# A change to a kernel

A Trainium2 kernel in Tile for eight cores. Each change is traced through the code before it is run; then its result is given, and at the end why.

## The inputs

From the reference program:

~~~python
D_MODEL = 1024
BATCH = 1
SEQ = 1024
DEPTH = 2
N_MIXERS = 2
N_A_LAYERS = (DEPTH + 1) // 2
N_B_LAYERS = DEPTH // 2
A_HEADS = 16
A_HEAD_DIM = 64
A_WIDTH = A_HEADS * A_HEAD_DIM
DILATION_PAIRS = ((128, 1), (512, 4), (2048, 16))
N_DIL = len(DILATION_PAIRS)
A_QBLOCK = 128
A_IN_COLS = N_DIL * 3 * A_WIDTH + A_WIDTH
SSM_INNER = 2 * D_MODEL
SSM_HEAD_DIM = 64
SSM_HEADS = SSM_INNER // SSM_HEAD_DIM
SSM_STATE = 128
SSM_GROUPS = 4
SSM_CONV = 5
SSM_CHUNK = 128
SSM_CONV_DIM = SSM_INNER + 2 * SSM_GROUPS * SSM_STATE
SSM_IN_COLS = SSM_INNER + SSM_CONV_DIM + 2 * SSM_HEADS
DEEPNORM_ALPHA = (2 * DEPTH) ** 0.25
DEEPNORM_BETA = (8 * DEPTH) ** -0.25
LN_EPS = 1e-5
RMS_EPS = 1e-5
kernel_name = "hybrid_dilated_attn_ssd_encoder"
_drawn_inputs = setup_float32
def setup_float32(seed: int = 0) -> dict:
    key = jax.random.key(0)
    ks = jax.random.split(key, 20)
    f32 = jnp.float32
    nrm = lambda k, shape, scale: jax.random.normal(k, shape, f32) * scale
    x = jax.random.normal(ks[0], (BATCH, SEQ, D_MODEL), f32)
    c = jax.random.normal(ks[1], (BATCH, D_MODEL), f32)
    ada_w = nrm(ks[2], (DEPTH, D_MODEL, 3 * D_MODEL), D_MODEL ** -0.5)
    ada_b = nrm(ks[3], (DEPTH, 3 * D_MODEL), 0.02)
    ln_g = 1.0 + nrm(ks[4], (DEPTH, D_MODEL), 0.02)
    ln_b = nrm(ks[5], (DEPTH, D_MODEL), 0.02)
    a_w_in = nrm(ks[6], (N_A_LAYERS, D_MODEL, A_IN_COLS), D_MODEL ** -0.5)
    a_w_out = nrm(ks[7], (N_A_LAYERS, A_WIDTH, D_MODEL), DEEPNORM_BETA * A_WIDTH ** -0.5)
    b_w_in = nrm(ks[8], (N_B_LAYERS, D_MODEL, SSM_IN_COLS), D_MODEL ** -0.5)
    b_conv_w = nrm(ks[9], (N_B_LAYERS, SSM_CONV, SSM_CONV_DIM), SSM_CONV ** -0.5)
    b_conv_b = nrm(ks[10], (N_B_LAYERS, SSM_CONV_DIM), 0.02)
    dt0 = jnp.exp(jax.random.uniform(ks[11], (N_B_LAYERS, 2, SSM_HEADS), f32,
                                     math.log(1e-3), math.log(1e-1)))
    b_dt_bias = dt0 + jnp.log(-jnp.expm1(-dt0))
    b_a_log = jnp.log(jax.random.uniform(ks[12], (N_B_LAYERS, 2, SSM_HEADS), f32, 1.0, 16.0))
    b_d = 1.0 + nrm(ks[13], (N_B_LAYERS, SSM_HEADS), 0.02)
    b_norm_w = 1.0 + nrm(ks[14], (N_B_LAYERS, SSM_INNER), 0.02)
    b_w_out = nrm(ks[15], (N_B_LAYERS, SSM_INNER, D_MODEL), DEEPNORM_BETA * SSM_INNER ** -0.5)
    return {"x": x, "c": c, "ada_w": ada_w, "ada_b": ada_b, "ln_g": ln_g, "ln_b": ln_b,
            "a_w_in": a_w_in, "a_w_out": a_w_out,
            "b_w_in": b_w_in, "b_conv_w": b_conv_w, "b_conv_b": b_conv_b,
            "b_dt_bias": b_dt_bias, "b_a_log": b_a_log, "b_d": b_d,
            "b_norm_w": b_norm_w, "b_w_out": b_w_out}
def setup_float32(seed=0):
    import zlib
    import numpy as np
    out = dict(_drawn_inputs(seed))
    spreads = {}
    factors = {'ada_b': 4.64, 'b_conv_b': 8.0, 'b_d': 8.0, 'b_norm_w': 8.0}
    for name, (base, spread) in spreads.items():
        noise = np.random.default_rng([zlib.crc32(name.encode()), seed]).standard_normal(out[name].shape)
        drawn = base * np.exp(spread * noise) if base else spread * noise
        out[name] = __import__('jax').numpy.asarray(drawn.astype(out[name].dtype))
    for name, factor in factors.items():
        out[name] = (out[name] * factor).astype(out[name].dtype)
    return out
def setup_inputs():
    return {k: jnp.asarray(v).astype(jnp.bfloat16) for k, v in setup_float32(0).items()}
~~~

## The kernel

This version passes the check below. Parts that the changes do not touch are left out, as marked.

~~~python
import numpy as np
import ml_dtypes
import concourse.bass as bass
from concourse import mybir
from concourse.replica_groups import get_cc_xor_peer_info
AF = mybir.ActivationFunctionType
ALU = mybir.AluOpType
AX = mybir.AxisListType
BF = mybir.dt.bfloat16
F32 = mybir.dt.float32
ALL = ("core_a", "core_b", "hbm")
GROUPS = [list(range(8))]
ALPHA = 4.0 ** 0.25
NEG = -1.0e30
def input_shard_spec():
    return {
        "ada_w": (None, None, ALL),
        "ada_b": (None, ALL),
        "b_norm_w": (None, ALL),
        "b_d": (None, ALL),
        "b_dt_bias": (None, None, ALL),
        "b_a_log": (None, None, ALL),
    }
# ... lines 24 to 44 left out
class _InOrder:
    def __init__(self, tc, eng):
        self.tc, self.eng = tc, eng
    def __getattr__(self, name):
        fn = getattr(self.eng, name)
        def call(*a, **k):
            r = fn(*a, **k)
            self.tc.keep_in_program_order(r)
            return r
        return call
def kernel(tc, ins, outs):
    nc = tc.nc
    VP, SP_, PP = _InOrder(tc, nc.vector), _InOrder(tc, nc.scalar), _InOrder(tc, nc.tensor)
# ... lines 58 to 63 left out
    V, S, PE, GP = nc.vector, nc.scalar, nc.tensor, nc.gpsimd
    with tc.sbuf_pool(name="persist", bufs=1) as pp, tc.tile_pool(name="dram", bufs=1, space=bass.MemoryType.DRAM) as dram:
# ... lines 66 to 69 left out
        masks = pp.tile([128, 5, 128], BF, name="masks")
        ident = masks[:, 0, :]
        m_le, m_ge, m_gt, m_lt = (masks[:, i, :] for i in (1, 2, 3, 4))
        prow = pp.tile([16, 128], BF, name="prow")
        prow2 = pp.tile([18, 128], BF, name="prow2")
        woa = pp.tile([128, 8, 1024], BF, name="woa")
        wob = pp.tile([128, 16, 1024], BF, name="wob")
        wz = pp.tile([128, 8, 264], BF, name="wz")
        wx = pp.tile([128, 8, 512], BF, name="wx")
        xown = pp.tile([128, 1024], BF, name="xown")
        g0b = pp.tile([128, 1024], BF, name="g0b")
        b0b = pp.tile([128, 1024], BF, name="b0b")
        par = pp.tile([128, 32], F32, name="par")
        modc = pp.tile([128, 2, 24], F32, name="modc")
        sm8 = pp.tile([128, 24], F32, name="sm8")
        diag = pp.tile([128, 20, 128], BF, name="diag")
        cvp = pp.tile([128, 24], F32, name="cvp")
        DI = pp.tile([128, 4, 128], BF, name="DI")
        G1 = pp.tile([128, 8], F32, name="G1")
        B1 = pp.tile([128, 8], F32, name="B1")
        ones = pp.tile([128, 128], BF, name="ones")
        crow = pp.tile([24, 128], BF, name="crow")
        smb = pp.tile([128, 20], BF, name="smb")
        nrm = pp.tile([128, 1024], BF, name="nrm")
        grow = pp.tile([128, 2, 1024], BF, name="grow")
        h1T = [pp.tile([128, 2, 128], BF, name=f"h1T{i}") for i in range(4)]
        def rsqrt(dst, src, pool, nm):
            mh = pool.tile([128, 1], F32, name=nm)
            V.memset(mh[:], -0.5)
            GP.tensor_tensor(out=dst, in0=src, in1=mh[:], op=ALU.pow)
        with tc.sbuf_pool(name="phA", bufs=1) as pa, tc.psum_pool(name="psg", bufs=4) as psg:
            hT = pa.tile([128, 8, 1024], BF, name="hT")
            qh = [pa.tile([128, 3, 1024], BF, name=f"q{h}") for h in range(2)]
            kh = [pa.tile([128, 3, 1024], BF, name=f"k{h}") for h in range(2)]
            wA = pa.tile([128, 8, 10, 128], BF, name="wA")
            adaw1 = pa.tile([128, 8, 384], BF, name="adaw1")
            biasT = pa.tile([128, 2, 640], BF, name="biasT")
            slp = pa.tile([128, 6], F32, name="slp")
            early_cm = tc.sbuf_pool(name="early", bufs=1)
            pe_ = early_cm.__enter__()
            adaw0 = pe_.tile([128, 8, 384], BF, name="adaw0")
            xs = pe_.tile([128, 8, 1024], BF, name="xs")
            dists = pe_.tile([128, 384], BF, name="dists")
            def ld(out, in_):
                tc.keep_in_program_order(nc.sync.dma_start(out=out, in_=in_))
# ... lines 115 to 120 left out
            warm = pa.tile([128, 1], F32, name="warm")
# ... lines 122 to 127 left out
            epsc = pa.tile([128, 1], F32, name="epsc")
            V.memset(epsc[:], 1e-5)
            aI = pa.tile([128, 2, 128], BF, name="aI")
# ... lines 131 to 135 left out
            pt = ps1.tile([128, 64], BF, name="ip")
            PE.transpose(pt[:, 0:14], prow[0:14, :], masks[0:14, 0, 0:14])
            V.tensor_copy(out=par[:, 0:14], in_=pt[:, 0:14])
            cth = pa.tile([128, 8], F32, name="cth")
            S.activation(out=cth[:], in_=par[:, 0:8], func=AF.Tanh, scale=0.5)
            cnd2 = pa.tile([128, 8], F32, name="cnd2")
            V.scalar_tensor_tensor(out=cnd2[:], in0=cth[:], scalar=1.0, in1=par[:, 0:8], op0=ALU.add, op1=ALU.mult)
            cnd = pa.tile([128, 8], BF, name="cnd")
            V.tensor_scalar(out=cnd[:], in0=cnd2[:], scalar1=0.5, scalar2=None, op0=ALU.mult)
            def mod(l, adw, after=None):
                mps = ps1.tile([128, 4], F32, name="ip")
# ... lines 147 to 150 left out
                mloc = pa.tile([128, 3], F32, name=f"mloc{l}")
                V.tensor_tensor(out=mloc[:], in0=mps[:, 0:3], in1=par[:, 8 + 3 * l:11 + 3 * l], op=ALU.add)
                mall = pa.tile([128, 8, 3], F32, name=f"mall{l}")
                with tc.collective(replica_groups=GROUPS, shared_outs=[mall[:]], sems=1) as cc:
                    inc = cc.remote_dma_broadcast_einops(mall[:], mloc[:], remote_sem=cc.sems[0], repeat="R p f -> S p R f")
                    if after is not None:
                        with tc.issue_after(cc.last_trigger.ins):
                            after(mloc)
                    cc.wait_inc(cc.sems[0], inc, acquire=[mall[:]])
                (V if l else VP).tensor_copy(out=modc[:, l, :], in_=mall[:].rearrange("p a b -> p (a b)"))
                (V if l else VP).tensor_scalar(out=modc[:, l, 8:16], in0=modc[:, l, 8:16], scalar1=1.0, scalar2=None, op0=ALU.add)
                return mall
            def hold(mloc):
                GP.tensor_copy(out=wA[:, 0, :, 0:1], in_=mloc[:, 0:1].unsqueeze(1).broadcast_to((128, 10, 1)))
                for g in (1, 2):
                    for h in range(2):
                        GP.memset(qh[h][64 - 64 * h:128 - 64 * h, g, :], 0.0)
                        GP.memset(kh[h][64 - 64 * h:128 - 64 * h, g, :], 0.0)
                for h in range(2):
                    GP.memset(kh[h][64 - 64 * h:65 - 64 * h, :, :], 1.0)
            def hold1(mloc):
                GP.tensor_copy(out=woa[:, 0, 0:1], in_=mloc[:, 0:1])
                GP.tensor_copy(out=wob[:, :, 0:1], in_=mloc[:, 0:1].unsqueeze(1).broadcast_to((128, 16, 1)))
# ... lines 174 to 176 left out
            def load_w(b):
                ld(wA[:, :, b, :], wAv[:, :, bass.ds(pid * 128 + b * 1024, 128)])
# ... lines 179 to 200 left out
            for k in range(8):
                tps[k] = (psg if k % 2 == 0 else ps1).tile([128, 8, 128], BF, name="g" if k % 2 == 0 else "ip")
                for t in range(8):
                    PE.transpose(tps[k][:, t, :], xs[:, t, k * 128:(k + 1) * 128], ident)
            def hT_half(k, hf):
                cs = slice(hf * 512, (hf + 1) * 512)
                src = tps[k][:].rearrange("p a b -> p (a b)")[:, cs]
                if k in (0, 1, 3, 4, 6):
                    VP.tensor_scalar(out=hT[:, k, cs], in0=src, scalar1=modc[:, 0, 8 + k:9 + k], scalar2=modc[:, 0, k:k + 1], op0=ALU.mult, op1=ALU.add)
                else:
                    SP_.activation(out=hT[:, k, cs], in_=src, func=AF.Identity, scale=modc[:, 0, 8 + k:9 + k], bias=modc[:, 0, k:k + 1])
# ... lines 212 to 223 left out
            vw = pl.tile([128, 3, 8, 256], BF, name="vw")
            mrow = pl.tile([65, 3, 1024], BF, name="mrow")
            GP.memset(vw[:, :, :, 64:192], 2.0)
            GP.memset(mrow[:], 0.0)
            def proj_half(b, hf):
                ip = ps1.tile([128, 512], F32, name="ip")
                for n, k in enumerate((1, 2, 0, 5, 3, 7, 4, 6)):
                    PE.matmul(ip[:], lhsT=wA[:, k, b, :], rhs=hT[:, k, hf * 512:(hf + 1) * 512], start=(n == 0), stop=(n == 7))
                return ip
            BANKS1 = [[[0, 7], [1, 2], [3, 4], [5, 6]], [[0, 1], [2, 3], [4, 5], [6, 7]], [[0, 1, 2, 3], [4, 5, 6, 7]]]
            BANKS2 = [[[4, 5], [0, 1], [2, 3], [6, 7]], BANKS1[1], BANKS1[2]]
            def tile_rows(ap, g, t):
                if g == 0:
                    return ap[:, t * 128:(t + 1) * 128]
                if g == 1:
                    r, b = divmod(t, 2)
                    return ap.rearrange("p (i r) -> p r i", r=4)[:, r, b * 128:(b + 1) * 128]
                return ap.rearrange("p (i r) -> p r i", r=8)[:, t, :]
            def win(g, t):
                if g == 0:
                    lo, hi = max(0, 128 * t - 64), min(1024, 128 * t + 192)
                    return lo, hi, lo - (128 * t - 64)
                if g == 1:
                    b = t % 2
                    lo, hi = (0, 192) if b == 0 else (64, 256)
                    return lo, hi, lo - (128 * b - 64)
                return 0, 128, 0
            def win_cols(ap, g, t):
                lo, hi, _ = win(g, t)
                if g == 0:
                    return ap[:, lo:hi]
                if g == 1:
                    return ap.rearrange("p (i r) -> p r i", r=4)[:, t // 2, lo:hi]
                return ap.rearrange("p (i r) -> p r i", r=8)[:, t, :]
            def score(g, tl, h, stat, mov, bias=True):
                bk = psg.tile([128, 512], F32, name="g")
                rng, o = [], 0
                for t in tl:
                    lo, hi, off = win(g, t)
                    rng.append((o, o + hi - lo, (0, 256, 512)[g] + off))
                    o += hi - lo
                if not bias:
                    pass
                elif len({(b - a, f) for a, b, f in rng}) == 1:
                    W, f = rng[0][1], rng[0][2]
                    PE.matmul(bk[:, 0:o].rearrange("p (a b) -> p a b", a=len(tl)), lhsT=ident,
                              rhs=biasT[:, h, f:f + W].unsqueeze(1).broadcast_to((128, len(tl), W)),
                              start=True, stop=False, skip_group_check=True)
                else:
                    for a, b, f in rng:
                        PE.matmul(bk[:, a:b], lhsT=ident, rhs=biasT[:, h, f:f + b - a], start=(a == 0), stop=False, skip_group_check=True)
                for (a, b, _), t in zip(rng, tl):
                    PE.matmul(bk[:, a:b], lhsT=tile_rows(stat, g, t), rhs=win_cols(mov, g, t), start=(not bias and a == 0), stop=(t == tl[-1]), skip_group_check=True)
                return bk, rng, o
            mt = pl.tile([128, 2, 3, 8], F32, name="mt")
            mtb = pl.tile([128, 48], BF, name="mtb")
            def max_bank(g, tl):
                for h in range(2):
                    bk, rng, o = score(g, tl, h, qh[h][:, g, :], kh[h][:, g, :], False)
                    for (a, b, f), t in zip(rng, tl):
                        junk = pl.tile([128, 256], BF, name="junk", bufs=2)
                        V.tensor_tensor_reduce(out=junk[:, 0:b - a], in0=bk[:, a:b], in1=biasT[:, h, f:f + b - a], scale=1.0, scalar=-3.0e38,
                                               op0=ALU.add, op1=ALU.max, accum_out=mt[:, h, g, t:t + 1])
            def qk_half(g, qi, hf):
                ip = proj_half(3 * g + qi, hf)
                cs = slice(hf * 512, (hf + 1) * 512)
                if qi == 0:
                    S.activation(out=qh[0][0:64, g, cs], in_=ip[0:64, :], func=AF.Copy, scale=0.125)
                    S.activation(out=qh[1][64:128, g, cs], in_=ip[64:128, :], func=AF.Copy, scale=0.125)
                else:
                    S.activation(out=kh[0][0:64, g, cs], in_=ip[0:64, :], func=AF.Copy)
                    V.tensor_copy(out=kh[1][64:128, g, cs], in_=ip[64:128, :])
            def v_quad(g, t0):
                ip = ps1.tile([128, 512], F32, name="ip")
                for ti in range(4):
                    for k in range(8):
                        PE.matmul(ip[:, ti * 128:(ti + 1) * 128], lhsT=tile_rows(hT[:, k, :], g, t0 + ti), rhs=wA[:, k, 3 * g + 2, :],
                                  start=(k == 0), stop=(k == 7))
                src = ip[:].rearrange("p (t h d) -> p t h d", t=4, h=2)
                S.activation(out=vw[:, g, t0:t0 + 4, 0:64], in_=src[:, :, 0, :], func=AF.Copy)
                S.activation(out=vw[:, g, t0:t0 + 4, 192:256], in_=src[:, :, 1, :], func=AF.Copy)
            gcol = pl.tile([128, 2, 8], BF, name="gcol")
            g16 = pl.tile([16, 128], BF, name="g16")
            gdr = dram.tile([16, 128], BF, name="gdr")
# ... lines 308 to 311 left out
            for g in range(2):
                for i_ in range(4):
                    qk_half(g + 1, *halves[i_])
                    max_bank(g, BANKS1[g][i_])
                    if g == 0 and i_ == 1:
                        mall1 = mod(1, adaw1, hold1)
                        ld(woa[:], ins["a_w_out"][0].rearrange("(k p) e -> p k e", p=128))
# ... lines 319 to 321 left out
                    if g == 1 and i_ == 2:
                        GP.tensor_copy(out=gcol[:, 0, :], in_=modc[:, 0, 16:24])
                        GP.tensor_copy(out=gcol[:, 1, :], in_=mall1[:].rearrange("p a b -> p (a b)")[:, 16:24])
                        gt = psg.tile([16, 128], BF, name="g")
                        PE.transpose(gt[:], gcol[:].rearrange("p l k -> p (l k)"), ident)
# ... lines 327 to 329 left out
            tg = pl.tile([128, 1024], BF, name="tg")
            sg = pl.tile([128, 1024], BF, name="sg")
            for hf in range(2):
                ip = proj_half(9, hf)
                cs = slice(hf * 512, (hf + 1) * 512)
                S.activation(out=tg[:, cs], in_=ip[:], func=AF.Tanh, scale=0.5)
                if hf == 1:
                    tc.keep_in_program_order(S.preload_act_table_set("natural_log_exp_and_others"))
                V.scalar_tensor_tensor(out=sg[:, cs], in0=tg[:, cs], scalar=1.0, in1=ip[:], op0=ALU.add, op1=ALU.mult)
            max_bank(2, BANKS1[2][0])
            max_bank(2, BANKS1[2][1])
            v_quad(0, 0)
            v_quad(0, 4)
            mTp = psg.tile([48, 128], BF, name="g")
            VP.tensor_copy(out=mtb[:], in_=mt[:].rearrange("p h g t -> p (h g t)"))
            PE.transpose(mTp[:], mtb[:], ident)
            mTn = pl.tile([48, 128], BF, name="mTn")
# ... lines 347 to 350 left out
            nmt = pl.tile([65, 1024], BF, name="nmt")
            nm = pl.tile([65, 1024], BF, name="nm")
# ... lines 353 to 356 left out
            for h in range(2):
                r = 64 - 64 * h
                ld(out=qh[h][r:r + 1, :, :], in_=nm[r:r + 1, :].unsqueeze(1).broadcast_to((1, 3, 1024)))
            ld(wz[:, :, 256:260], bwv[:, :, bass.ds(pid * 4 + 5120, 4)])
            ld(wz[:, :, 260:264], bwv[:, :, bass.ds(pid * 4 + 5152, 4)])
            ld(wz[:, :, 0:256], bwv[:, :, bass.ds(pid * 256, 256)])
            ld(wx[:, :, 0:256], bwv[:, :, bass.ds(pid * 256 + 2048, 256)])
            ld(wx[:, :, 256:384], bwv[:, :, bass.ds(grp * 128 + 4096, 128)])
            ld(wx[:, :, 384:512], bwv[:, :, bass.ds(grp * 128 + 4608, 128)])
            for t, nm_ in ((g0b, "ln_g"), (b0b, "ln_b")):
                ld(t[:], ins[nm_][0:1, :].broadcast_to((128, 1024)))
            pt = psg.tile([128, 64], BF, name="g")
            PE.transpose(pt[:, 0:18], prow2[0:18, :], masks[0:18, 0, 0:18])
            VP.tensor_copy(out=par[:, 14:32], in_=pt[:, 0:18])
            cp = psg.tile([128, 64], BF, name="g")
# ... lines 372 to 378 left out
            VP.tensor_tensor(out=B1[:], in0=par[:, 22:30], in1=modc[:, 1, 8:16], op=ALU.mult)
            VP.tensor_tensor(out=B1[:], in0=B1[:], in1=modc[:, 1, 0:8], op=ALU.add)
            for k in range(8):
                (VP if k < 5 else GP).tensor_tensor(out=woa[:, k, :], in0=woa[:, k, :], in1=grow[:, 0, :], op=ALU.mult)
            for k in range(6):
                (GP if k < 6 else VP).tensor_tensor(out=wob[:, k, :], in0=wob[:, k, :], in1=grow[:, 1, :], op=ALU.mult)
            for g in (1, 2):
                for t0 in (0, 4):
# ... lines 387 to 390 left out
            ACC = [[ps2.tile([128, 512], F32, name=f"acc{h}{i}") for i in range(2)] for h in range(2)]
            started = set()
            def pv(g, t, h, P):
# ... lines 394 to 400 left out
                elif g == 1:
                    r = t // 2
                    for bnk in range(2):
                        a, b2 = max(lo, bnk * 128), min(hi, bnk * 128 + 128)
                        if a < b2:
                            segs.append((bnk, lambda T, a=a, b2=b2, bnk=bnk: T.rearrange("p (i r) -> p r i", r=4)[:, r, a - bnk * 128:b2 - bnk * 128], P[:, a - lo:b2 - lo]))
                else:
                    for bnk in range(2):
                        segs.append((bnk, lambda T: T.rearrange("p (i r) -> p r i", r=8)[:, t, :], P[:, bnk * 64:(bnk + 1) * 64]))
                for bnk, of, rhs in segs:
                    PE.matmul(of(ACC[h][bnk][:]), lhsT=vw[:, g, t, 128 * h:128 * h + 128], rhs=rhs,
                              start=((bnk, h) not in started), stop=False, skip_group_check=True)
                    started.add((bnk, h))
            for g in (2, 1, 0):
                for tl in BANKS2[g]:
                    for h in range(2):
                        by_dve = h == 1 and tl != [6, 7]
                        bk, rng, o = score(g, tl, h, kh[h][:, g, :], qh[h][:, g, :], not by_dve)
                        p_ = pl.tile([128, 512], BF, name="p", bufs=6)
                        if by_dve:
                            sc = pl.tile([128, 512], F32, name="sc", bufs=3)
                            if len({(b - a, f) for a, b, f in rng}) == 1:
                                W, f = rng[0][1], rng[0][2]
                                V.tensor_tensor(out=sc[:, 0:o].rearrange("p (a b) -> p a b", b=W), in0=bk[:, 0:o].rearrange("p (a b) -> p a b", b=W),
                                                in1=biasT[:, h, f:f + W].unsqueeze(1).broadcast_to((128, len(tl), W)), op=ALU.add)
                            else:
                                for a, b, f in rng:
                                    V.tensor_tensor(out=sc[:, a:b], in0=bk[:, a:b], in1=biasT[:, h, f:f + b - a], op=ALU.add)
                        S.activation(out=p_[:, 0:o], in_=(sc if by_dve else bk)[:, 0:o], func=AF.Exp)
                        for (a, b, _), t in zip(rng, tl):
                            pv(g, t, h, p_[:, a:b])
            yT = pl.tile([128, 1024], BF, name="yT")
            yw = pl.tile([128, 1024], BF, name="ywt")
            rz = pl.tile([128, 1024], BF, name="rz")
            lnz = pl.tile([128, 1024], F32, name="lnz")
            for hf in range(2):
                cs = slice(hf * 512, (hf + 1) * 512)
                S.activation(out=lnz[0:64, cs], in_=ACC[0][hf][64:128, :], func=AF.Ln)
                S.activation(out=lnz[64:128, cs], in_=ACC[1][hf][0:64, :], func=AF.Ln)
                S.activation(out=rz[:, cs], in_=lnz[:, cs], func=AF.Exp, scale=-1.0)
                VP.tensor_tensor(out=yw[0:64, cs], in0=ACC[0][hf][0:64, :], in1=sg[0:64, cs], op=ALU.mult)
                VP.tensor_tensor(out=yw[64:128, cs], in0=ACC[1][hf][64:128, :], in1=sg[64:128, cs], op=ALU.mult)
                VP.tensor_tensor(out=yT[:, cs], in0=yw[:, cs], in1=rz[:, cs], op=ALU.mult)
            for k in range(9, 16):
                VP.tensor_tensor(out=wob[:, k, :], in0=wob[:, k, :], in1=grow[:, 1, :], op=ALU.mult)
            def busy(n, bank):
                for _ in range(n):
                    PP.matmul(bank[:], lhsT=ident, rhs=woa[:, 0, 0:256], start=True, stop=True, skip_group_check=True)
            yR = pl.tile([128, 8, 128], BF, name="yR")
            with tc.collective(replica_groups=GROUPS, shared_outs=[yR[:]], sems=1) as cc:
                inc = cc.remote_dma_broadcast_einops(yR[:], yT[:].rearrange("p (s f) -> p s f", s=8), remote_sem=cc.sems[0],
                                                     rearrange="R p S f -> S p R f")
                cc.wait_inc(cc.sems[0], inc, acquire=[yR[:]])
            ops = [psg.tile([128, 256], F32, name="g") for _ in range(4)]
            ps2_cm.__exit__(None, None, None)
# ... lines 456 to 462 left out
            st = pl.tile([128, 4, 6], F32, name="st")
# ... lines 464 to 467 left out
            spare = ps3.tile([128, 256], F32, name="t")
            busy(17, spare)
            mv = pl.tile([128, 2], F32, name="mv")
            VP.bn_aggr(out=mv[:], in_=st[:])
            lv = pl.tile([128, 1], F32, name="lv")
            S.activation(out=lv[:], in_=mv[:, 1:2], func=AF.Ln, bias=epsc[:])
            rstd = pl.tile([128, 1], F32, name="rstd")
            S.activation(out=rstd[:], in_=lv[:], func=AF.Exp, scale=-0.5)
            nmr = pl.tile([128, 1], F32, name="nmr")
            VP.scalar_tensor_tensor(out=nmr[:], in0=mv[:, 0:1], scalar=-1.0, in1=rstd[:], op0=ALU.mult, op1=ALU.mult)
            for qd in range(4):
                src = ops[qd][:]
                dst = nrm[:, qd * 256:(qd + 1) * 256]
                if qd % 2 == 0:
                    VP.tensor_scalar(out=dst, in0=src, scalar1=rstd[:], scalar2=nmr[:], op0=ALU.mult, op1=ALU.add)
                else:
                    S.activation(out=dst, in_=src, func=AF.Identity, scale=rstd[:], bias=nmr[:])
            for q in range(4):
                tp = ps3.tile([128, 2, 128], BF, name="t")
# ... lines 487 to 489 left out
                for i in range(2):
                    k = q * 2 + i
                    if q % 2 == 0:
                        VP.tensor_scalar(out=h1T[q][:, i, :], in0=tp[:, i, :], scalar1=G1[:, k:k + 1], scalar2=B1[:, k:k + 1], op0=ALU.mult, op1=ALU.add)
                    else:
                        S.activation(out=h1T[q][:, i, :], in_=tp[:, i, :], func=AF.Identity, scale=G1[:, k:k + 1], bias=B1[:, k:k + 1])
            spare = psg.tile([128, 256], F32, name="g")
# ... lines 497 to 499 left out
        with tc.sbuf_pool(name="phB", bufs=1, reuse_waits="tile") as pb, tc.psum_pool(name="pq", bufs=2) as pq:
            Hb = pb.tile([128, 4, 8, 2, 128], BF, name="H")
            H = [Hb[:, i] for i in range(4)]
            with tc.collective(replica_groups=GROUPS, shared_outs=[Hb[:]], sems=4) as cc:
                incs = [cc.remote_dma_broadcast_einops(H[i].rearrange("p r k s -> p r (k s)"), h1T[i][:].rearrange("p k s -> p (k s)"),
                                                       remote_sem=cc.sems[i], repeat="R p f -> S p R f") for i in range(4)]
                for i in range(4):
                    cc.wait_inc(cc.sems[i], incs[i], acquire=[H[i]])
            def busy2(n):
                bank = pq.tile([128, 512], F32, name="ip", bufs=3)
                for _ in range(n):
                    PP.matmul(bank[:], lhsT=ident, rhs=nrm[:, 0:512], start=True, stop=True, skip_group_check=True)
            busy2(11)
            ax1 = pb.tile([128, 1024], F32, name="ax1")
            g1b = pb.tile([128, 1024], BF, name="g1b")
            b1b = pb.tile([128, 1024], BF, name="b1b")
            ld(out=g1b[:], in_=ins["ln_g"][1:2, :].broadcast_to((128, 1024)))
            ld(out=b1b[:], in_=ins["ln_b"][1:2, :].broadcast_to((128, 1024)))
            for i in range(20):
                VP.tensor_scalar(out=diag[:, i, :], in0=ident, scalar1=cvp[:, i:i + 1], scalar2=None, op0=ALU.mult)
            for h in range(4):
                VP.tensor_scalar(out=DI[:, h, :], in0=ident, scalar1=sm8[:, 16 + h:17 + h], scalar2=None, op0=ALU.mult)
            xpad = pb.tile([128, 4, 1028], BF, name="xpad")
            V.memset(xpad[:, :, 0:2], 0.0)
            V.memset(xpad[:, :, 1026:1028], 0.0)
            dtp = pq.tile([128, 8, 8], F32, name="lp", bufs=3)
            first = [pq.tile([128, 512], F32, name="ip", bufs=3) for n in range(3)]
            def xbc(ip, j, hf, ks):
                for k in ks:
                    PE.matmul(ip[:], lhsT=wx[:, k, j * 128:(j + 1) * 128], rhs=H[k // 2][:, hf * 4:hf * 4 + 4, k % 2, :], start=(k == 0), stop=(k == 7))
            for q in range(4):
                ks = (2 * q, 2 * q + 1)
                for c in range(8):
                    for k in ks:
                        PE.matmul(dtp[:, c, :], lhsT=H[q][:, c, k % 2, :], rhs=wz[:, k, 256:264], start=(c == 0 and k == 0), stop=(c == 7 and k == 7), skip_group_check=True)
                for n, j in enumerate((2, 3, 0)):
                    xbc(first[n], j, 0, ks)
            dt = pb.tile([128, 8, 8], F32, name="dt")
            dta = pb.tile([128, 2, 64], F32, name="dta")
            acb = pb.tile([128, 8, 8], BF, name="acb")
            dtv = dt[:].rearrange("p a b -> p (a b)")
            VP.tensor_tensor(out=dt[:], in0=dtp[:], in1=sm8[:, 0:8].unsqueeze(1).broadcast_to((128, 8, 8)), op=ALU.add)
            S.activation(out=dta[:, 0, :], in_=dtv, func=AF.Abs)
            S.activation(out=dta[:, 0, :], in_=dta[:, 0, :], func=AF.Exp, scale=-1.0)
            S.activation(out=dta[:, 1, :], in_=dta[:, 0, :], func=AF.Ln, bias=1.0)
            VP.scalar_tensor_tensor(out=dtv, in0=dtv, scalar=0.0, in1=dta[:, 1, :], op0=ALU.max, op1=ALU.add)
            VP.tensor_tensor(out=acb[:], in0=dt[:], in1=sm8[:, 8:16].unsqueeze(1).broadcast_to((128, 8, 8)), op=ALU.mult)
            acv = acb[:].rearrange("p c (d h) -> p c d h", d=2)
            odm = [m_le, m_ge]
            sdm = [m_gt, m_lt]
            def evac(ip, j, hf):
                dst = xpad[:, j, 2 + hf * 512:2 + (hf + 1) * 512]
                if hf == 0 or j in (0, 3):
                    V.tensor_copy(out=dst, in_=ip[:])
                else:
                    S.activation(out=dst, in_=ip[:], func=AF.Copy)
            for n, j in enumerate((2, 3, 0)):
                if n % 2 == 0:
                    V.tensor_copy(out=xpad[:, j, 2:514], in_=first[n][:])
                else:
                    S.activation(out=xpad[:, j, 2:514], in_=first[n][:], func=AF.Copy)
            dps = pq.tile([128, 3, 64], F32, name="tp", bufs=2)
# ... lines 562 to 568 left out
            dec = pb.tile([128, 3, 64], F32, name="dec")
            S.activation(out=dec[:], in_=dps[:], func=AF.Exp)
            wst = pb.tile([128, 64], F32, name="wst")
            V.tensor_tensor(out=wst[:], in0=dec[:, 1, :], in1=dtv, op=ALU.mult)
            Lx = pb.tile([128, 8, 2, 512], BF, name="Lx")
            def seg(c, d):
                A = pb.tile([128, 4, 128], BF, name="A", bufs=6)
                (GP if (2 * c + d) % 3 == 2 else V).tensor_tensor(
                    out=A[:], in0=sdm[d].unsqueeze(1).broadcast_to((128, 4, 128)),
                    in1=acv[:, c, d, :].unsqueeze(2).broadcast_to((128, 4, 128)), op=ALU.mult)
                lp = pq.tile([128, 512], F32, name="lp", bufs=3)
                for h in range(4):
                    PE.matmul(lp[:, h * 128:(h + 1) * 128], lhsT=A[:, h, :], rhs=odm[d], start=True, stop=True)
                return S.activation(out=Lx[:, c, d, :], in_=lp[:], func=AF.Exp)
            lst = [(c, d) for c in range(8) for d in range(2)]
            def cols(j, hf):
                ip = pq.tile([128, 512], F32, name="ip", bufs=3)
                xbc(ip, j, hf, range(8))
                evac(ip, j, hf)
            xc = pb.tile([128, 4, 1024], BF, name="xc")
            def conv(j, a, b):
                cp = pq.tile([128, 512], F32, name="ip", bufs=3)
                for t in range(5):
                    PE.matmul(cp[:, 0:b - a], lhsT=diag[:, j * 5 + t, :], rhs=xpad[:, j, a + t:b + t], start=(t == 0), stop=(t == 4))
                with tc.issue_after(last_exp.ins):
                    S.activation(out=xc[:, j, a:b], in_=cp[:, 0:b - a], func=AF.Silu, bias=cvp[:, 20 + j:21 + j])
            for n in range(4):
                if n < 2:
                    cols(*((1, 0), (2, 1))[n])
                for c, d in lst[4 * n:4 * n + 4]:
                    last_exp = seg(c, d)
            def conv_v(j, a, b):
                acc = pb.tile([128, 384], F32, name="cacc", bufs=2)
                V.tensor_scalar(out=acc[:, 0:b - a], in0=xpad[:, j, a:b], scalar1=cvp[:, j * 5:j * 5 + 1], scalar2=None, op0=ALU.mult)
                for t in range(1, 5):
                    V.scalar_tensor_tensor(out=acc[:, 0:b - a], in0=xpad[:, j, a + t:b + t], scalar=cvp[:, j * 5 + t:j * 5 + t + 1], in1=acc[:, 0:b - a],
                                           op0=ALU.mult, op1=ALU.add)
                with tc.issue_after(last_exp.ins):
                    S.activation(out=xc[:, j, a:b], in_=acc[:, 0:b - a], func=AF.Silu, bias=cvp[:, 20 + j:21 + j])
            for j in (2, 3):
                conv(j, 0, 384)
            cols(3, 1)
            cols(0, 1)
            for j in (0, 1):
                conv_v(j, 0, 384)
            V.tensor_tensor(out=ax1[:], in0=nrm[:], in1=g0b[:], op=ALU.mult)
            V.tensor_tensor(out=ax1[:], in0=ax1[:], in1=b0b[:], op=ALU.add)
            V.tensor_scalar(out=ax1[:], in0=ax1[:], scalar1=ALPHA, scalar2=None, op0=ALU.mult)
            for k in range(6, 9):
                VP.tensor_tensor(out=wob[:, k, :], in0=wob[:, k, :], in1=grow[:, 1, :], op=ALU.mult)
            xn = pb.tile([128, 8, 384], BF, name="xn")
            xdt = pb.tile([128, 8, 512], BF, name="xdt")
            St = pb.tile([128, 8, 512], BF, name="St")
            Hs = pb.tile([128, 8, 2, 256], BF, name="Hs")
            dt4 = dt[:].rearrange("p c (d h) -> p c d h", d=2)
            ws4 = wst[:].rearrange("p (c d h) -> p c d h", c=8, d=2)
            xsts = {}
            def chunk_x(c, eng=None):
                cs = slice(c * 128, (c + 1) * 128)
                tp = pq.tile([128, 3, 128], BF, name="tp", bufs=2)
                for j in range(3):
                    PE.transpose(tp[:, j, :], xc[:, j, cs], ident)
                if c < 3:
                    V.tensor_copy(out=xn[:, c, :], in_=tp[:].rearrange("p a b -> p (a b)"))
                else:
                    S.activation(out=xn[:, c, :], in_=tp[:].rearrange("p a b -> p (a b)"), func=AF.Copy)
                xv4 = xn[:, c, 0:256].rearrange("p (h q) -> p h q", h=4).unsqueeze(1).broadcast_to((128, 2, 4, 64))
                xsts[c] = pb.tile([128, 2, 4, 64], BF, name="xst", bufs=3)
                (eng or V).tensor_tensor(out=xsts[c][:], in0=xv4, in1=ws4[:, c, :, :].unsqueeze(3).broadcast_to((128, 2, 4, 64)), op=ALU.mult)
            def chunk_s(c):
                sp = pq.tile([128, 512], F32, name="lp", bufs=3)
                PE.matmul(sp[:], lhsT=xn[:, c, 256:384], rhs=xsts.pop(c)[:].rearrange("p d h q -> p (d h q)"), start=True, stop=True)
                S.activation(out=St[:, c, :], in_=sp[:], func=AF.Copy)
            def mix(c):
                xv4 = xn[:, c, 0:256].rearrange("p (h q) -> p h q", h=4).unsqueeze(1).broadcast_to((128, 2, 4, 64))
                GP.tensor_tensor(out=xdt[:, c, :].rearrange("p (d h q) -> p d h q", d=2, h=4), in0=xv4,
                                 in1=dt4[:, c, :, :].unsqueeze(3).broadcast_to((128, 2, 4, 64)), op=ALU.mult)
            def cbl(c):
                cs = slice(c * 128, (c + 1) * 128)
                cb = pq.tile([128, 128], F32, name="tp", bufs=2)
                PE.matmul(cb[:], lhsT=xc[:, 2, cs], rhs=xc[:, 3, cs], start=True, stop=True)
                cbm = pb.tile([128, 2, 128], BF, name="cbm", bufs=2)
                V.tensor_tensor(out=cbm[:], in0=cb[:].unsqueeze(1).broadcast_to((128, 2, 128)), in1=masks[:, 1:3, :], op=ALU.mult)
                Lv = Lx[:, c, :, :].rearrange("p d (h l) -> p d h l", h=4)
                V.tensor_tensor(out=Lv, in0=Lv, in1=cbm[:].unsqueeze(2).broadcast_to((128, 2, 4, 128)), op=ALU.mult)
            def entering(c, d):
                p = (c - 1, c + 1)[d]
                if p < 0 or p > 7:
                    return None
                if p in (0, 7) and p == (0, 7)[d]:
                    return St[:, p, d * 256:(d + 1) * 256]
                return Hs[:, c, d, :]
            def step(c, d, eng=False):
                cn = (c + 1, c - 1)[d]
                src = entering(c, d)
                tm = pb.tile([128, 4, 64], BF, name=f"tm{d}", bufs=2)
                (GP if eng else V).tensor_tensor(out=tm[:], in0=src.rearrange("p (h q) -> p h q", h=4),
                                in1=dec[:, 2, c * 8 + d * 4:c * 8 + d * 4 + 4].unsqueeze(2).broadcast_to((128, 4, 64)), op=ALU.mult)
                (GP if eng else V).tensor_tensor(out=Hs[:, cn, d, :], in0=tm[:].rearrange("p h q -> p (h q)"), in1=St[:, c, d * 256:(d + 1) * 256], op=ALU.add)
            for c in range(3):
                chunk_x(c, GP if c < 2 else V)
            for c in range(3):
                chunk_s(c)
                if c > 0:
                    step(c, 0)
            for a, b in ((640, 1024), (384, 640)):
                for j in (2, 3):
                    conv(j, a, b)
            for c in range(3):
                mix(c)
            for c in (4, 3):
                cbl(c)
            for c in (5, 2, 6):
                cbl(c)
            cols(1, 1)
            for c in (1, 7, 0):
                cbl(c)
            for a, b in ((640, 1024), (384, 640)):
                for j in (0, 1):
                    conv(j, a, b)
            sz = pb.tile([128, 8, 256], BF, name="sz")
            def zcol(c):
                zp = pq.tile([128, 256], F32, name="ip", bufs=3)
                for k in range(8):
                    PE.matmul(zp[:], lhsT=H[k // 2][:, c, k % 2, :], rhs=wz[:, k, 0:256], start=(k == 0), stop=(k == 7))
                S.activation(out=sz[:, c, :], in_=zp[:], func=AF.Silu)
            pending = [4, 3, 5, 2, 6, 1, 7, 0]
            def znext():
                if pending:
                    zcol(pending.pop(0))
            chunk_x(7)
            chunk_x(6)
            znext()
            chunk_s(7)
            chunk_x(5)
            znext()
            chunk_s(6)
            step(6, 1)
            chunk_x(4)
            mix(4)
            chunk_s(5)
            step(5, 1)
            chunk_x(3)
            mix(3)
            znext()
# ... lines 714 to 717 left out
            pay = pb.tile([128, 8, 258], BF, name="pay")
            ss = pb.tile([128, 8], F32, name="ss")
            later = {4: [(3, 0)], 3: [(4, 1)], 5: [(4, 0)], 2: [(3, 1)], 6: [(5, 0)], 1: [(2, 1)], 7: [(6, 0)], 0: [(1, 1)]}
            tos, ygs = {}, {}
            def stage_a(c):
                for cc_, d in later[c]:
                    step(cc_, d, d == 1 and cc_ < 4)
                cs = slice(c * 128, (c + 1) * 128)
                dirs = [d for d in range(2) if entering(c, d) is not None]
                yo = pq.tile([128, 512], F32, name="lp", bufs=3)
                for d in dirs:
                    PE.matmul(yo[:, d * 256:(d + 1) * 256], lhsT=xc[:, 3, cs], rhs=entering(c, d), start=True, stop=True, skip_group_check=True)
                to = pb.tile([128, 512], BF, name="to", bufs=3)
                a, b = 4 * dirs[0], 4 * dirs[-1] + 4
                V.tensor_tensor(out=to[:, 64 * a:64 * b].rearrange("p (e q) -> p e q", q=64), in0=yo[:, 64 * a:64 * b].rearrange("p (e q) -> p e q", q=64),
                                in1=dec[:, 0, c * 8 + a:c * 8 + b].unsqueeze(2).broadcast_to((128, b - a, 64)), op=ALU.mult)
                tos[c] = [to[:, 256 * d:256 * d + 256] for d in dirs]
            def stage_b(c):
                to = tos.pop(c)
                yp = pq.tile([128, 256], F32, name="ip", bufs=3)
                for h in range(4):
                    hs = slice(h * 64, (h + 1) * 64)
                    PE.matmul(yp[:, hs], lhsT=DI[:, h, :], rhs=xn[:, c, hs], start=(h == 0), stop=False, skip_group_check=True)
                    for d in range(2):
                        PE.matmul(yp[:, hs], lhsT=Lx[:, c, d, h * 128:(h + 1) * 128], rhs=xdt[:, c, d * 256 + h * 64:d * 256 + (h + 1) * 64],
                                  start=False, stop=False, skip_group_check=True)
                for n, o in enumerate(to):
                    PE.matmul(yp[:], lhsT=ident, rhs=o, start=False, stop=(n == len(to) - 1), skip_group_check=True)
                ygs[c] = pb.tile([128, 256], BF, name="yg", bufs=3)
                V.tensor_tensor(out=ygs[c][:], in0=yp[:], in1=sz[:, c, :], op=ALU.mult)
            def stage_c(c):
                yg = ygs.pop(c)
                tp = pq.tile([128, 2, 128], BF, name="tp", bufs=2)
                for j in range(2):
                    PE.transpose(tp[:, j, :], yg[:, j * 128:(j + 1) * 128], ident)
                for j in range(2):
                    S.activation(out=pay[:, c, j * 128:(j + 1) * 128], in_=tp[:, j, :], func=AF.Identity, scale=par[:, 30 + j:31 + j])
                sq = pb.tile([128, 256], BF, name="sq", bufs=2)
                S.activation(out=sq[:], in_=yg[:], func=AF.Square, accum_out=ss[:, c:c + 1])
# ... lines 757 to 769 left out
            yB = pb.tile([128, 8, 258], BF, name="xpad")
            with tc.collective(replica_groups=GROUPS, shared_outs=[yB[:]], sems=1) as cc:
                inc = cc.remote_dma_broadcast_einops(yB[:], pay[:], remote_sem=cc.sems[0], rearrange="R p S f -> S p R f")
                cc.wait_inc(cc.sems[0], inc, acquire=[yB[:]])
            eps2 = pb.tile([128, 1], F32, name="eps2")
            V.memset(eps2[:], 1e-5)
            sst = pb.tile([128, 1], F32, name="sst")
            rs = pb.tile([128, 1], F32, name="rs")
# ... lines 778 to 780 left out
            r2 = pb.tile([128, 1024], F32, name="r2")
            st2 = pb.tile([128, 3, 6], F32, name="st2")
            for n, (a, b) in enumerate(((0, 512), (512, 896), (896, 1024))):
                op = pq.tile([128, 512], F32, name="lp", bufs=3)
                for R in range(8):
                    for j in range(2):
                        PP.matmul(op[:, 0:b - a], lhsT=yB[:, R, j * 128:(j + 1) * 128], rhs=wob[:, 2 * R + j, a:b], start=(R == 0 and j == 0), stop=(R == 7 and j == 1))
                VP.scalar_tensor_tensor(out=r2[:, a:b], in0=op[:, 0:b - a], scalar=rs[:], in1=ax1[:, a:b], op0=ALU.mult, op1=ALU.add)
                VP.bn_stats(out=st2[:, n, :], in_=r2[:, a:b])
            n2 = pb.tile([128, 1024], BF, name="n2")
            mv2 = pb.tile([128, 2], F32, name="mv2")
            VP.bn_aggr(out=mv2[:], in_=st2[:])
            VP.scalar_tensor_tensor(out=n2[:, 0:512], in0=r2[:, 0:512], scalar=mv2[:, 0:1], in1=g1b[:, 0:512], op0=ALU.subtract, op1=ALU.mult)
            rstd2 = pb.tile([128, 1], F32, name="rstd2")
            S.activation(out=sst[:], in_=mv2[:, 1:2], func=AF.Ln, bias=eps2[:])
            S.activation(out=rstd2[:], in_=sst[:], func=AF.Exp, scale=-0.5)
            nmr2 = pb.tile([128, 1], F32, name="nmr2")
            VP.scalar_tensor_tensor(out=nmr2[:], in0=mv2[:, 0:1], scalar=-1.0, in1=rstd2[:], op0=ALU.mult, op1=ALU.mult)
            o2 = pb.tile([128, 1024], BF, name="o2")
            S.activation(out=n2[:, 512:1024], in_=r2[:, 512:1024], func=AF.Identity, scale=rstd2[:], bias=nmr2[:])
            VP.scalar_tensor_tensor(out=o2[:, 0:512], in0=n2[:, 0:512], scalar=rstd2[:], in1=b1b[:, 0:512], op0=ALU.mult, op1=ALU.add)
            VP.tensor_tensor(out=n2[:, 512:1024], in0=n2[:, 512:1024], in1=g1b[:, 512:1024], op=ALU.mult)
            VP.tensor_tensor(out=o2[:, 512:1024], in0=n2[:, 512:1024], in1=b1b[:, 512:1024], op=ALU.add)
            fin = Hb[:].rearrange("p a r k s -> p (a r k s)").rearrange("p (r f) -> p r f", r=8)
            with tc.collective(replica_groups=GROUPS, shared_outs=[fin], sems=2) as cc:
                for arm in tc.SwitchCoreId([mybir.EngineType.Pool]):
                    rank = arm.logical % 8
                    to = get_cc_xor_peer_info(arm.logical, rank, node_id_4=arm.node_id_4)
                    mask, eng = 0, 8
                    for bit in range(16):
                        if to.peer_dma_mask >> bit & 1 and mask.bit_count() < eng:
                            mask |= 1 << bit
                    assert mask.bit_count() == eng
                    for hf in range(2):
                        cs = slice(hf * 512, (hf + 1) * 512)
                        cc.remote_dma(fin[:, rank, cs], o2[:, cs], remote_sem=cc.sems[hf], pid=to.peer_pid,
                                      routing_id=to.peer_routing_id, dma_engine_mask=mask)
                    if rank == 0:
                        for hf in range(2):
                            cc.wait_inc(cc.sems[hf], 8 * eng, acquire=[fin[:, :, hf * 512:(hf + 1) * 512]])
            ov = out.rearrange("(r p) d -> p r d", p=128)
            for hf in range(2):
                cs = slice(hf * 512, (hf + 1) * 512)
                nc.sync.dma_start(out=ov[:, :, cs], in_=fin[:, :, cs])
~~~

## The check

Each version is built for the chip and then run in the instruction-level simulator with its race detector on. The run must end, and the outputs must be finite and agree with the reference within bounds. A version can fail by a data race, a semaphore race, a deadlock, NaN or inf, wrong values, a read of memory that it has not written, or a refusal by the build. The simulator fills memory that was never written with NaN and refuses most reads of bytes that still belong to an earlier tile. Tile gives a tile its slot at its first write; tiles of one tag take their slots in the order in which the code first writes them, while other ready work may be reordered; a deadlock over slots is found when the kernel is built.

## Change 1, to the kernel above

~~~diff
--- before.py
+++ after.py
@@ -414,7 +414,7 @@
             for g in (2, 1, 0):
                 for tl in BANKS2[g]:
                     for h in range(2):
-                        by_dve = h == 1 and tl != [6, 7]
+                        by_dve = (h == 1 or (g > 0 and tl in BANKS2[g][1::2])) and tl != [6, 7]
                         bk, rng, o = score(g, tl, h, kh[h][:, g, :], qh[h][:, g, :], not by_dve)
                         p_ = pl.tile([128, 512], BF, name="p", bufs=6)
                         if by_dve:
@@ -440,7 +440,9 @@
                 S.activation(out=rz[:, cs], in_=lnz[:, cs], func=AF.Exp, scale=-1.0)
                 VP.tensor_tensor(out=yw[0:64, cs], in0=ACC[0][hf][0:64, :], in1=sg[0:64, cs], op=ALU.mult)
                 VP.tensor_tensor(out=yw[64:128, cs], in0=ACC[1][hf][64:128, :], in1=sg[64:128, cs], op=ALU.mult)
-                VP.tensor_tensor(out=yT[:, cs], in0=yw[:, cs], in1=rz[:, cs], op=ALU.mult)
+            for hf in range(2):
+                cs = slice(hf * 512, (hf + 1) * 512)
+                (VP if hf else GP).tensor_tensor(out=yT[:, cs], in0=yw[:, cs], in1=rz[:, cs], op=ALU.mult)
             for k in range(9, 16):
                 VP.tensor_tensor(out=wob[:, k, :], in0=wob[:, k, :], in1=grow[:, 1, :], op=ALU.mult)
             def busy(n, bank):
@@ -608,9 +610,9 @@
             for j in (2, 3):
                 conv(j, 0, 384)
             cols(3, 1)
-            cols(0, 1)
             for j in (0, 1):
                 conv_v(j, 0, 384)
+            cols(0, 1)
             V.tensor_tensor(out=ax1[:], in0=nrm[:], in1=g0b[:], op=ALU.mult)
             V.tensor_tensor(out=ax1[:], in0=ax1[:], in1=b0b[:], op=ALU.add)
             V.tensor_scalar(out=ax1[:], in0=ax1[:], scalar1=ALPHA, scalar2=None, op0=ALU.mult)
@@ -666,14 +668,14 @@
                                 in1=dec[:, 2, c * 8 + d * 4:c * 8 + d * 4 + 4].unsqueeze(2).broadcast_to((128, 4, 64)), op=ALU.mult)
                 (GP if eng else V).tensor_tensor(out=Hs[:, cn, d, :], in0=tm[:].rearrange("p h q -> p (h q)"), in1=St[:, c, d * 256:(d + 1) * 256], op=ALU.add)
             for c in range(3):
-                chunk_x(c, GP if c < 2 else V)
+                chunk_x(c, GP if c == 1 else V)
+            for a, b in ((640, 1024), (384, 640)):
+                for j in (2, 3):
+                    conv(j, a, b)
             for c in range(3):
                 chunk_s(c)
                 if c > 0:
                     step(c, 0)
-            for a, b in ((640, 1024), (384, 640)):
-                for j in (2, 3):
-                    conv(j, a, b)
             for c in range(3):
                 mix(c)
             for c in (4, 3):
@@ -795,14 +797,16 @@
             S.activation(out=sst[:], in_=mv2[:, 1:2], func=AF.Ln, bias=eps2[:])
             S.activation(out=rstd2[:], in_=sst[:], func=AF.Exp, scale=-0.5)
             nmr2 = pb.tile([128, 1], F32, name="nmr2")
+            o2 = pb.tile([128, 1024], BF, name="o2")
+            VP.scalar_tensor_tensor(out=o2[:, 0:256], in0=n2[:, 0:256], scalar=rstd2[:], in1=b1b[:, 0:256], op0=ALU.mult, op1=ALU.add)
             VP.scalar_tensor_tensor(out=nmr2[:], in0=mv2[:, 0:1], scalar=-1.0, in1=rstd2[:], op0=ALU.mult, op1=ALU.mult)
-            o2 = pb.tile([128, 1024], BF, name="o2")
             S.activation(out=n2[:, 512:1024], in_=r2[:, 512:1024], func=AF.Identity, scale=rstd2[:], bias=nmr2[:])
-            VP.scalar_tensor_tensor(out=o2[:, 0:512], in0=n2[:, 0:512], scalar=rstd2[:], in1=b1b[:, 0:512], op0=ALU.mult, op1=ALU.add)
+            VP.scalar_tensor_tensor(out=o2[:, 256:512], in0=n2[:, 256:512], scalar=rstd2[:], in1=b1b[:, 256:512], op0=ALU.mult, op1=ALU.add)
             VP.tensor_tensor(out=n2[:, 512:1024], in0=n2[:, 512:1024], in1=g1b[:, 512:1024], op=ALU.mult)
             VP.tensor_tensor(out=o2[:, 512:1024], in0=n2[:, 512:1024], in1=b1b[:, 512:1024], op=ALU.add)
+            PIECES = ((0, 256), (256, 512), (512, 1024))
             fin = Hb[:].rearrange("p a r k s -> p (a r k s)").rearrange("p (r f) -> p r f", r=8)
-            with tc.collective(replica_groups=GROUPS, shared_outs=[fin], sems=2) as cc:
+            with tc.collective(replica_groups=GROUPS, shared_outs=[fin], sems=3) as cc:
                 for arm in tc.SwitchCoreId([mybir.EngineType.Pool]):
                     rank = arm.logical % 8
                     to = get_cc_xor_peer_info(arm.logical, rank, node_id_4=arm.node_id_4)
@@ -811,14 +815,12 @@
                         if to.peer_dma_mask >> bit & 1 and mask.bit_count() < eng:
                             mask |= 1 << bit
                     assert mask.bit_count() == eng
-                    for hf in range(2):
-                        cs = slice(hf * 512, (hf + 1) * 512)
-                        cc.remote_dma(fin[:, rank, cs], o2[:, cs], remote_sem=cc.sems[hf], pid=to.peer_pid,
+                    for n, (a, b) in enumerate(PIECES):
+                        cc.remote_dma(fin[:, rank, a:b], o2[:, a:b], remote_sem=cc.sems[n], pid=to.peer_pid,
                                       routing_id=to.peer_routing_id, dma_engine_mask=mask)
                     if rank == 0:
-                        for hf in range(2):
-                            cc.wait_inc(cc.sems[hf], 8 * eng, acquire=[fin[:, :, hf * 512:(hf + 1) * 512]])
+                        for n, (a, b) in enumerate(PIECES):
+                            cc.wait_inc(cc.sems[n], 8 * eng, acquire=[fin[:, :, a:b]])
             ov = out.rearrange("(r p) d -> p r d", p=128)
-            for hf in range(2):
-                cs = slice(hf * 512, (hf + 1) * 512)
-                nc.sync.dma_start(out=ov[:, :, cs], in_=fin[:, :, cs])
+            for a, b in PIECES:
+                nc.sync.dma_start(out=ov[:, :, a:b], in_=fin[:, :, a:b])
~~~

### Trace

1. The diff in order.
 - Attention `by_dve`: some h=0 banks leave the PE bias path. Touches tags `g` (4, PSUM), `p` (6), `sc` (3), and `biasT[:, 0]`.
 - `yT`: the final product moves to its own loop, half 0 on GpSimd and half 1 on VP.
 - `cols(0, 1)` moves behind the two `conv_v` calls. Tag `ip` (3), `xpad[:, 0]`.
 - `chunk_x(0)` multiplies on V rather than GP. Tag `xst` (3).
 - Four `conv` calls move ahead of `chunk_s(0..2)`. Tags `ip`, `lp`, `xc`.
 - `o2` is named earlier and its first half is written in two pieces.
 - The last collective has three semaphores and three pieces, as do the waits and output DMAs.

2. `by_dve` by hand. `BANKS2[2][1::2]` is `[[4,5,6,7]]`; `BANKS2[1][1::2]` is `[[2,3],[6,7]]`, and `tl != [6, 7]` removes the latter. The newly affected units are h=0 with g=2 tiles 4..7, and h=0 with g=1 tiles 2,3. For g=0 the `g > 0` term keeps the old choice.
 - g=2: every `win` is (0,128,0), so rng is (0,128,512), (128,256,512), (256,384,512), (384,512,512). The set has one member, W=128, f=512, and `biasT[:, 0, 512:640]` ends exactly at 640. Both 3-D views are (128,4,128).
 - g=1: t=2 gives lo,hi=0,192, off 64, f=320; t=3 gives 64,256, off 0, f=256. The set has two members, so the else branch adds `biasT[:, 0, 320:512]` to columns 0:192 and `biasT[:, 0, 256:448]` to 192:384. All 384 columns of `sc` that the Exp reads are written.

3. Does the bank keep a clearing matmul when the bias matmul is gone? `start=(not bias and a == 0)` makes the first data matmul the start, since its a is 0. The later tiles use disjoint columns whose bits that start cleared, so they overwrite. Stop falls on `t == tl[-1]`. The sum is q·k first and bias second in fp32, then Exp. The max row in `nm` enters through row 64 of `qh[0]` and the ones of `kh[0]`, both inside the data matmul, so removing the bias matmul does not lose it. V takes one PSUM input (`bk`) and one SBUF input (`biasT`), which is legal.

4. Can the new delay disorder the accumulation in `ACC`? The `started` set marks (bnk, 0) on the first `pv` of g=2, tiles 0..3, h=0. That unit stays off DVE: `[0,1,2,3]` is not in the odd slice. If its start came after another matmul, it would clear that matmul's bits. The units now slowed come later, so the start is not pushed back. Later matmuls carry start=False and may add in any order within rounding. `p` is first written in code order, so the first unit's probabilities are never overtaken in that tag. For h=1 the start unit was already on DVE and still is.

5. Slots in that loop. A unit holds one `g` bank until V's add is read out, one of three `sc` until Exp, one of six `p` until its `pv`. Each release depends only on the same unit's next stage, and no stage waits for a later unit. `sc` 4 waits on the Exp of `sc` 1, which needs only `p` space freed by earlier `pv` calls. No cycle is formed.

6. `yT`. Half 0: `GP.tensor_tensor(out=yT[:, cs], in0=yw[:, cs], in1=rz[:, cs])`. All three are bf16 tiles in SBUF, so GpSimd's lack of PSUM access does not apply. `yw[0:64]` and `yw[64:128]` for 0:512 come from VP, `rz` 0:512 from Scalar; both are written in the preceding loop. The broadcast reads all of `yT`, written as 0:512 by GP and 512:1024 by VP, with Tile's tracked dependencies on both. Could a Pool-queue wait close a cycle with VP? VP's ordered list is the four `yw` products, `yT` half 1, then `wob` 9..15; none reads GP's half. Closed by those operand lists. The Q7 warning about consecutive Pool instructions concerns reads of another core's partitions; the producers here are other engines.

7. `cols(0, 1)` after `conv_v`. `evac` writes `xpad[:, 0, 514:1026]`; `conv_v(0, 0, 384)` reads up to column 387, and `conv_v(1, ...)` reads row 1. Columns 2:514 of row 0 came from `first[2]`, row 1 from `cols(1, 0)`. The first reader of the moved bytes is `conv(0, 640, 1024)`, far below. The sequence of `ip` allocations is conv 2, conv 3, cols(3,1), cols(0,1), unchanged because `conv_v` uses SBUF `cacc`. Each `cacc` use has its own buffer of the two.

8. `xst` and the moved convs. `chunk_x(0)`, `(1)`, `(2)` fill three `xst` slots; `chunk_s(0..2)` read them afterwards. The convs between them take no `xst`. The fourth `xst` is `chunk_x(7)`, below `chunk_s(2)`, and its slot 0 is freed by the `chunk_s(0)` matmul. `chunk_x` transposes use `xc[:, 0:3, 0:384]`, written by `conv(2,0,384)` and the two `conv_v` calls, not by the moved ones.

9. Do the moved convs find their input? j=2: a=640,b=1024 reads up to 1027; `cols(2, 1)` ran in the n=1 trip and 1026:1028 is memset. j=3: `cols(3, 1)` stands above. Widths are 384 and 256, inside one 512-column bank. Their Silu trails `last_exp`, still the final `seg`. They hold `ip`, while `chunk_s` takes `lp`; the `ip` sequence through these convs and on to `cols(1, 1)` is unchanged, since `chunk_x` and `chunk_s` never use it. `step(1,0)` reads `St[:, 0]` and `St[:, 1]`, `step(2,0)` reads `Hs[:, 2, 0]` and `St[:, 2]`, all after their `chunk_s`.

10. Final norm. VP order is now n2 0:512, o2 0:256, nmr2, o2 256:512, n2 second half times `g1b`, o2 second half. The early piece needs `n2[:, 0:256]`, `rstd2` and `b1b`; `rstd2` is written by the Exp above it. Scalar's `n2[:, 512:1024]` waits for `nmr2`, which VP issues after the early piece without needing Scalar again. The three writes cover 0:256, 256:512 and 512:1024, every column once. `o2` has its own tag, so naming it earlier changes no reuse.

11. Last collective. PIECES are (0,256), (256,512), (512,1024). `fin` is 4·8·2·128 = 8192 columns seen as 8 by 1024, so `fin[:, rank, a:b]` is in bounds and destinations of ranks and pieces are disjoint. On each semaphore eight senders add `eng` = 8, giving 64 = `8 * eng`; with one DMA per sender per semaphore, only all eight completions reach 64. Three pieces on two semaphores would have broken this, but `sems=3` and indices 0,1,2 match. Is three too many? The H collective takes four. Could a piece be read early? Each wait acquires `fin[:, :, a:b]`, and the output DMA reads exactly that slice. Each peer run is at least 256·2 = 512 bytes over 128 partitions, far from any descriptor limit. Overwriting `Hb` on core 0 is guarded by the same `shared_outs=[fin]` over the whole buffer.

12. Weighing. No fault was found. The riskiest new access is the three-way split, where a semaphore shared between pieces would allow an early read; `remote_sem=cc.sems[n]` with `cc.wait_inc(cc.sems[n], 8 * eng, acquire=[fin[:, :, a:b]])` closes it. Next is the GpSimd half of `yT`, closed by its all-SBUF operands. What remains is how the left-out lines and the scheduler interact with the new order. The forecast is a pass.

Verdict before the run: it passes the check (chance of passing: 90 in 100).

### Result

The version passed the check.

## Why change 1 passed

A near version was refused by the build:

~~~text
ValueError: I-1241 (InstTensorTensor): ins[0], tensor 'acc10_997', is in PSUM, which the Pool engine (nc.gpsimd) cannot read or write, and the compiler refuses it. Issue this instruction on nc.vector or nc.scalar, or give it a tensor in SBUF
~~~

From that version to this one:

~~~diff
--- before.py
+++ after.py
@@ -440,8 +440,8 @@
                 S.activation(out=rz[:, cs], in_=lnz[:, cs], func=AF.Exp, scale=-1.0)
                 VP.tensor_tensor(out=yw[0:64, cs], in0=ACC[0][hf][0:64, :], in1=sg[0:64, cs], op=ALU.mult)
-                (VP if hf else GP).tensor_tensor(out=yw[64:128, cs], in0=ACC[1][hf][64:128, :], in1=sg[64:128, cs], op=ALU.mult)
+                VP.tensor_tensor(out=yw[64:128, cs], in0=ACC[1][hf][64:128, :], in1=sg[64:128, cs], op=ALU.mult)
             for hf in range(2):
                 cs = slice(hf * 512, (hf + 1) * 512)
-                VP.tensor_tensor(out=yT[:, cs], in0=yw[:, cs], in1=rz[:, cs], op=ALU.mult)
+                (VP if hf else GP).tensor_tensor(out=yT[:, cs], in0=yw[:, cs], in1=rz[:, cs], op=ALU.mult)
             for k in range(9, 16):
                 VP.tensor_tensor(out=wob[:, k, :], in0=wob[:, k, :], in1=grow[:, 1, :], op=ALU.mult)
~~~

The place where this change could most easily break is the work moved to GpSimd in the normalisation after attention. In the near version the Pool half of the loop was `yw[64:128, cs]`, whose `in0` is `ACC[1][hf][64:128, :]`. `ACC` comes from `ps2.tile(...)` with names `acc{h}{i}`, so it is PSUM. With `hf` = 0 the operand is `acc10`, exactly the tensor the message names as `ins[0]`, and the build refused it. The deciding rule is in the message and in the Trainium skill's PSUM page alike: the Pool engine can neither read nor write PSUM.

The passing version keeps both `yw` products, the only `VP` instructions there that read `ACC`, on Vector. It gives GpSimd only `tensor_tensor(out=yT[:, cs], in0=yw[:, cs], in1=rz[:, cs], op=ALU.mult)` for half 0. `yT`, `yw` and `rz` are all `pl.tile` tiles in bf16. The line that creates `pl` is not printed; the accepted build agrees with it being SBUF. The producers of those columns are Vector (`yw`) and Scalar (`rz`), with dependencies that Tile tracks. With the separate loop, the half 0 product of `yT` no longer sits between the two halves' `yw` products.

The trace in hindsight. Step 6 decided it: it checked the Pool operand's memory, although it took `pl` as SBUF without a printed line. The counts in steps 2 and 11 recount correctly: `biasT` columns 320:512, 256:448 and 512:640, and 8 senders times 8 = 64 on each of three semaphores.

Step 7's statement "Each `cacc` use has its own buffer of the two" stands: `conv_v` runs only for j = 0 and 1, which fills two, and the later j = 0, 1 calls use `conv`, not `conv_v`. 

The run settles the doubts about slots and races in the simulator; the chip was not run. Step 12 named the left-out lines as a remaining risk.

To carry over. When one instruction of a Vector chain moves to GpSimd, trace each of its operands to the pool that made it: an instruction with an operand in PSUM cannot move as it stands, while here the product whose operands, `out` included, are all in SBUF may move.
